# A change to a kernel

A Trainium2 kernel in Tile for eight cores. Each change is traced through the code before it is run; then its result is given, and at the end why.

## The inputs

From the reference program:

~~~python
D_MODEL = 1024
BATCH = 1
SEQ = 1024
DEPTH = 2
N_META = 16
BLOCK = 128
MLA_HEADS = 4
Q_LORA = 256
KV_LORA = 256
QK_NOPE = 128
QK_ROPE = 64
QK_HEAD = QK_NOPE + QK_ROPE
V_HEAD = 128
MLA_WIDTH = MLA_HEADS * V_HEAD
RET_HEADS = 4
RET_HEAD = 128
RET_WIDTH = RET_HEADS * RET_HEAD
MIX_WIDTH = MLA_WIDTH + RET_WIDTH
IN_SIZES = (Q_LORA, KV_LORA, QK_ROPE, RET_WIDTH, RET_WIDTH, RET_WIDTH, RET_WIDTH)
N_IN = sum(IN_SIZES)
D_FF = -(-(8 * D_MODEL) // (3 * 256)) * 256
ROPE_BASE = 10000.0
EPS = 1e-6
NEG_INF = -1e30
kernel_name = "hybrid_mla_retention_swiglu"
_drawn_inputs = setup_float32
def setup_float32(seed: int = 0) -> dict:
    key = jax.random.key(0)
    ks = jax.random.split(key, 20)
    def w(k, shape, fan_in):
        return jax.random.normal(k, shape, jnp.float32) * fan_in ** -0.5
    def gain(k, shape):
        return 1.0 + 0.02 * jax.random.normal(k, shape, jnp.float32)
    return {
        "x": jax.random.normal(ks[0], (BATCH, SEQ, D_MODEL), jnp.float32),
        "meta_tokens": jax.random.normal(ks[1], (N_META, D_MODEL), jnp.float32),
        "attn_norm_g": gain(ks[2], (DEPTH, D_MODEL)),
        "w_in": w(ks[3], (DEPTH, D_MODEL, N_IN), D_MODEL),
        "q_a_norm_g": gain(ks[4], (DEPTH, Q_LORA)),
        "w_q_b": w(ks[5], (DEPTH, Q_LORA, MLA_HEADS * QK_HEAD), Q_LORA),
        "kv_a_norm_g": gain(ks[6], (DEPTH, KV_LORA)),
        "w_kv_b": w(ks[7], (DEPTH, KV_LORA, MLA_HEADS * (QK_NOPE + V_HEAD)), KV_LORA),
        "q_norm_g": gain(ks[8], (DEPTH, QK_HEAD)),
        "k_norm_g": gain(ks[9], (DEPTH, QK_HEAD)),
        "mla_out_norm_g": gain(ks[10], (DEPTH, MLA_WIDTH)),
        "ret_norm_g": gain(ks[11], (DEPTH, RET_WIDTH)),
        "ret_norm_b": 0.02 * jax.random.normal(ks[12], (DEPTH, RET_WIDTH), jnp.float32),
        "w_out": w(ks[13], (DEPTH, MIX_WIDTH, D_MODEL), MIX_WIDTH),
        "ffn_norm_g": gain(ks[14], (DEPTH, D_MODEL)),
        "w_gate_up": w(ks[15], (DEPTH, D_MODEL, 2 * D_FF), D_MODEL),
        "w_down": w(ks[16], (DEPTH, D_FF, D_MODEL), D_FF),
    }
def setup_float32(seed=0):
    import zlib
    import numpy as np
    out = dict(_drawn_inputs(seed))
    spreads = {}
    factors = {'q_a_norm_g': 4.605,
     'q_norm_g': 4.995,
     'k_norm_g': 4.458,
     'mla_out_norm_g': 3.331,
     'ret_norm_g': 6.061,
     'ret_norm_b': 5.621,
     'ffn_norm_g': 3.393}
    for name, (base, spread) in spreads.items():
        noise = np.random.default_rng([zlib.crc32(name.encode()), seed]).standard_normal(out[name].shape)
        drawn = base * np.exp(spread * noise) if base else spread * noise
        out[name] = __import__('jax').numpy.asarray(drawn.astype(out[name].dtype))
    for name, factor in factors.items():
        out[name] = (out[name] * factor).astype(out[name].dtype)
    return out
def setup_inputs():
    return {k: jnp.asarray(v).astype(jnp.bfloat16) for k, v in setup_float32(0).items()}
~~~

## The kernel

This version passes the check below. Parts that the changes do not touch are left out, as marked.

~~~python
import ml_dtypes
import numpy as np
import concourse.bass as bass
import concourse.tile as tile
from concourse import mybir
F32 = mybir.dt.float32
BF = mybir.dt.bfloat16
FH = mybir.dt.float16
ACT = mybir.ActivationFunctionType
ALU = mybir.AluOpType
AX = mybir.AxisListType
ALL = ("core_a", "core_b", "hbm")
GROUPS = [list(range(8))]
T = 130
EPS = 1e-6
# ... lines 16 to 18 left out
def host_tables():
# ... lines 20 to 22 left out
    ks = 128.0 ** -0.5
    t = {}
    rope = np.zeros((8, 128, 4, T), np.float32)
# ... lines 26 to 32 left out
    for c in range(8):
# ... lines 34 to 36 left out
        rope[c, :, 0] = np.tile(np.cos(am).T, (4, 1))
        rope[c, :, 1] = np.tile(np.sin(am).T, (4, 1))
        rope[c, :, 2] = np.tile(np.cos(ar).T, (2, 1))
        rope[c, :, 3] = np.tile(np.sin(ar).T, (2, 1))
# ... lines 41 to 58 left out
    xi = np.broadcast_to(np.stack([np.exp((idx + 1) * lg[h]) for h in range(4)])[None], (128, 4, 128))
    zeta = np.stack([np.exp((127 - idx) * lg[h]) * ks for h in range(4)], 1)
# ... lines 61 to 67 left out
    def rot(D, n):
        m = np.zeros((128, 128))
        for b in range(n):
            for i in range(D // 2):
                m[b * D + i, b * D + i + D // 2] = -1.0
                m[b * D + i + D // 2, b * D + i] = 1.0
        return m
# ... lines 75 to 88 left out
def kernel(tc, ins, outs):
    nc = tc.nc
    V, S, G, P, SY = nc.vector, nc.scalar, nc.gpsimd, nc.tensor, nc.sync
    tabs = {k: nc.inline_tensor(np.ascontiguousarray(v), name="tab_" + k) for k, v in host_tables().items()}
# ... lines 93 to 95 left out
    with ExitStack() as st:
        cp = st.enter_context(tc.sbuf_pool(name="cst", bufs=1))
        wp = st.enter_context(tc.sbuf_pool(name="wts", bufs=1))
        ap_ = st.enter_context(tc.sbuf_pool(name="act", bufs=1))
        pp = st.enter_context(tc.psum_pool(name="ps", bufs=1))
        def mm(shape=(128, 512), dt=F32, n=None):
            return pp.tile(list(shape), dt, name="mm", tag="mm", bufs=4)
        def big(shape, dt=F32):
            return pp.tile(list(shape), dt, name="big", tag="big", bufs=2)
        SH = {"kh16": ("x16", 2), "rv16": ("x16", 2), "qh16": ("x16", 2), "rk_": ("rn", 1), "rqn": ("rn", 1), "sqn": ("sqn", 1),
              "sqn2": ("sqn", 1), "xt": ("b2k", 2), "mt": ("b2k", 2), "sq": ("b2k", 2), "om": ("b2k", 2), "hT": ("hg", 1), "identf": ("on", 2)}
        def act(name, shape, dt, bufs=1):
            tag, bufs = SH.get(name, (name, bufs))
# ... lines 109 to 126 stand in the diff
        V.memset(ga2[:], 0.0)
        gb = cp.tile([40, 128], BF, name="gb")
        off = {"k_norm_g": 8, "q_norm_g": 10}
        S.dma_start(out=ga2[0:4, 0:128], in_=ins["kv_a_norm_g"].rearrange("l (k p) -> (l k) p", p=128))
        SY.dma_start(out=ga2[8:10, 0:192], in_=ins["k_norm_g"][:, :])
        mats = cp.tile([128, 640], FH, name="mats")
        S.dma_start(out=mats[:], in_=tabs["mats"][:, :])
        pc = cp.tile([128, 164], F32, name="pc")
        G.dma_start(out=pc[:], in_=tabs["percore"][bass.ds(pid * 128, 128), :])
        mask = cp.tile([128, 1024], BF, name="mask")
# ... lines 137 to 143 stand in the diff
            G.dma_start(out=gb[r:r + k, :], in_=ins[n].rearrange("l (k p) -> (l k) p", p=128))
            off[n] = r
            r += k
        ident = mats[:, 0:128]
        r64T, r128T, dupT, rdupT = [mats[:, 128 * i:128 * i + 128] for i in range(1, 5)]
        o1024, o256, o1 = [ones[:, 128 * i:128 * i + 128] for i in range(3)]
        opar = [ones[:, 384 + 128 * i:512 + 128 * i] for i in range(2)]
        identb = ones[:, 640:768]
        dec = cst[:, 0:512]
# ... lines 153 to 181 stand in the diff
        V.memset(pmz2[:], 0.0)
        qmz = cp.tile([128, 3, 4, 32], FH, name="qmz")
        V.memset(qmz[:], 0.0)
        sz = cp.tile([128, 2, 128], FH, name="sz")
        V.memset(sz[:], 0.0)
        mallv = cp.tile([128, 512], FH, name="mallv")
# ... lines 188 to 193 stand in the diff
            w = {}
            win = ins["w_in"][l].rearrange("(k p) n -> p k n", p=128)
            wa = wp.tile([128, 8, 576], BF, name="wa", tag="wa", bufs=1)
            SY.dma_start(out=wa[:, :, 256:576], in_=win[:, :, 256:576])
            wkv = wp.tile([128, 2, 1024], BF, name="wkv", tag="wkv", bufs=1)
            SY.dma_start(out=wkv[:], in_=ins["w_kv_b"][l].rearrange("(k p) n -> p k n", p=128))
            SY.dma_start(out=wa[:, :, 0:256], in_=win[:, :, 0:256])
            wq = wp.tile([128, 2, 768], BF, name="wq", tag="wq", bufs=1)
            w["a"], w["kv"], w["q"] = wa, wkv, wq
            for i, nm in ((1, "rk"), (2, "rv"), (0, "rq"), (3, "rg")):
# ... lines 204 to 217 left out
        def fload(l, w):
# ... lines 219 to 231 left out
        def powm(o, i, eps):
            S.activation(o, i, ACT.Ln, bias=epsc[:, 0:1] if eps == EPS else epsc[:, 1:2])
            S.activation(o, o, ACT.Exp, scale=-0.5)
        GRP = ((0, 3), (3, 3), (6, 2))
        class Norm:
            def __init__(self, gain, TT):
# ... lines 238 to 240 left out
                self.ps = None
            def feed(self, a, n):
                TT = self.TT
                S.activation(self.sq[:, a:a + n, 0:TT], h[:, a:a + n, 0:TT], ACT.Square)
                if self.ps is None:
                    self.ps = mm([128, T])
                for k in range(a, a + n):
                    P.matmul(self.ps[:, 0:TT], o1024, self.sq[:, k, 0:TT], start=k == 0, stop=k == 7)
            def scale(self, a, n, eng):
                eng.tensor_tensor(self.hg[:, a:a + n, 0:self.TT], h[:, a:a + n, 0:self.TT],
# ... lines 251 to 256 stand in the diff
                for a in range(0, 6, 2):
                    V.tensor_tensor(hn[:, a:a + 2, 0:TT], self.hg[:, a:a + 2, 0:TT],
                                    bc(rs[:, 0:TT].unsqueeze(1), [128, 2, TT]), op=ALU.mult)
                for k in (6, 7):
                    V.scalar_tensor_tensor(hn[:, k, 0:TT], h[:, k, 0:TT], self.gain[:, k:k + 1], rs[:, 0:TT], op0=ALU.mult, op1=ALU.mult)
                return hn
        def lin(ps, w, c0, n, src, t0, t1):
# ... lines 264 to 277 stand in the diff
            hn = na.finish()
# ... lines 279 to 339 stand in the diff
                P.matmul(pvm[:], ckn[:, k, 128:130], wv[:, k, :, 128:256], start=k == 0, stop=k == 1)
            S.copy(mvsend[:], pvm[:])
            with tc.collective(replica_groups=GROUPS, shared_outs=[KT[:], VA[:], mallv[:]], sems=4, stream="kv") as cc:
                inc = []
                for j in range(2):
                    inc.append(cc.remote_dma_broadcast_einops(KT[:, j].rearrange("p r a t -> p r (a t)"),
                                                              ksend[:, j].rearrange("p a t -> p (a t)"),
                                                              remote_sem=cc.sems[j], repeat="R p f -> S p R f"))
                i3 = cc.remote_dma_broadcast_einops(mallv[0:16, :], mvsend[:], remote_sem=cc.sems[3], repeat="R p f -> S (R p) f")
                inc.append(cc.remote_dma_broadcast_einops(VA[:], vsend[:], remote_sem=cc.sems[2], repeat="R p f -> S p R f"))
                for j in range(2):
# ... lines 351 to 441 stand in the diff
                P.transpose(pv2[:, i, :], rv16[:, i, 0:128], ident)
            S.copy(rv[:], pv2[:])
            pm = mm([2, 8, 128], FH)
            for i in range(4):
# ... lines 446 to 451 stand in the diff
            usend = act("usend", [128, 512], FH)
            S.copy(usend[:], pu[:].rearrange("p a f -> p (a f)"))
            with tc.collective(replica_groups=GROUPS, shared_outs=[mall[:], UA[:]], sems=2, stream="u") as cc:
                i1 = cc.remote_dma_broadcast_einops(mall[0:16].rearrange("p a f -> p (a f)"), msend[:].rearrange("p a f -> p (a f)"),
                                                    remote_sem=cc.sems[0], repeat="R p f -> S (R p) f")
                i2 = cc.remote_dma_broadcast_einops(UA[:], usend[:], remote_sem=cc.sems[1], repeat="R p f -> S p R f")
# ... lines 458 to 491 stand in the diff
            smm = act("smm", [128, 4, 16], F32)
            nb = act("nb", [128, 4], F32)
            ssum = act("ssum", [128, 8], F32)
            oss = act("oss", [128, 8], F32)
            y = act("y", [128, 8, T], FH)
            hd = {}
            def metascores():
                psm_ = mm([128, 4, 16])
                for hh in range(4):
                    P.matmul(psm_[:, hh, :], qn[:, hh, 0:128], KT[:, hh // 2, :, hh % 2, 128:130], start=True, stop=False)
                    P.matmul(psm_[:, hh, :], qrz[:, hh, 0:128], KT[:, hh // 2, :, 2, 128:130], start=False, stop=True)
                V.tensor_reduce(mx[:], psm_[:], axis=AX.X, op=ALU.max)
                S.copy(smm[:], psm_[:])
            def scores(hh):
# ... lines 506 to 514 left out
            def probs(hh):
                pr_ = act("pr_", [128, 1024], FH, bufs=2)
                S.activation(pr_[:], hd["S", hh][:], ACT.Exp, bias=nb[:, hh:hh + 1], scale=sc, accum_out=ssum[:, hh:hh + 1])
                S.activation(pmz2[:, hh % 2, 0:16], smm[:, hh, :], ACT.Exp, bias=nb[:, hh:hh + 1], scale=sc, accum_out=ssum[:, 4 + hh:5 + hh])
                s_ = ssum[:, hh:hh + 1]
                G.tensor_tensor(s_, s_, ssum[:, 4 + hh:5 + hh], op=ALU.add)
                G.tensor_scalar(oss[:, 4 + hh:5 + hh], s_, s_, EPS, op0=ALU.mult, op1=ALU.mult)
                hd["P", hh] = pr_
            def turn(hh):
# ... lines 524 to 530 left out
                V.tensor_copy(out=ptm[:], in_=hd["X"][:, hh, :])
                hd["T", hh] = (pt, ptm)
            def values(hh):
                pt, ptm = hd["T", hh]
                po = hd["O"][:, hh, :]
                P.matmul(po, ptm[:], mallv[:, 128 * hh:128 * hh + 128], start=True, stop=False)
                for i in range(8):
                    P.matmul(po, pt[:, i, :], VA[:, i, 128 * hh:128 * hh + 128], start=False, stop=i == 7)
# ... lines 539 to 546 left out
            def onorm(hh):
                hd["N", hh] = rms_rows(hd["O"][:, hh, :], oss[:, 4 + hh:5 + hh], oss[:, hh:hh + 1], "on")
            def yout(hh):
                P.transpose(hd["X"][:, 4 + hh, :], hd["N", hh][:], ident)
                S.activation(y[:, hh, 0:128], hd["X"][:, 4 + hh, :], ACT.Copy, scale=GB[:, mo + hh:mo + hh + 1])
            def stack(src, nm):
                ps = mm([128, 128])
# ... lines 554 to 571 left out
            def metastate():
                kmz = act("kmz", [128, 4, 128], FH)
                G.tensor_tensor(kmz[:], mall[:, 0, :].rearrange("p (h d) -> p h d", h=4), bc(zeta[:, 4:8].unsqueeze(2), [128, 4, 128]), op=ALU.mult)
                pu0 = mm([128, 4, 128])
                for i in range(4):
                    P.matmul(pu0[:, i, :], kmz[:, i, :], mall[:, 1, 128 * i:128 * i + 128], start=True, stop=True)
                u0 = act("u0", [128, 4, 128], FH)
                S.copy(u0[:], pu0[:])
                return u0
            def state(u0):
                pst_ = mm([128, 4, 128])
                for i in range(4):
                    P.matmul(pst_[:, i, :], diag[:, i, :], u0[:, i, :], start=True, stop=False)
                    for c in range(8):
                        P.matmul(pst_[:, i, :], diag[:, 4 * c + 4 + i, :], UA[:, c, 128 * i:128 * i + 128], start=False, stop=c == 7)
                sst = act("sst", [128, 4, 128], FH)
                S.copy(sst[:], pst_[:])
                return sst
            def cross(sst):
                por = mm([128, 4, 128])
                for i in range(4):
                    P.matmul(por[:, i, :], srt[:, i, :], rv[:, i, :], start=True, stop=False)
                    P.matmul(por[:, i, :], qx[:, i, :], sst[:, i, :], start=False, stop=True)
                return gnorm(por, 4, "orn")
            def yret(orn):
                prT = mm([128, 4, 128], FH)
                for i in range(4):
                    P.transpose(prT[:, i, :], orn[:, i, :], ident)
                tt = act("tt", [128, 4, 128], F32)
                V.tensor_tensor(tt[:], prT[:], sg[:, :, 0:128], op=ALU.mult)
                V.tensor_tensor(y[:, 4:8, 0:128], tt[:], sgb[:, :, 0:128], op=ALU.add)
            def mq_scores():
                for i, src in enumerate((qn, qrz, qh)):
                    G.tensor_copy(out=qmz[:, i, :, 0:2], in_=src[:, :, 128:130])
                qm = [qmz[:, i].rearrange("p h i -> p (h i)") for i in range(3)]
# ... lines 607 to 615 left out
                sume = act("sume", [128, 3], F32)
# ... lines 617 to 620 left out
            def mq_ret(qm):
# ... lines 622 to 630 left out
            def mq_out():
# ... lines 632 to 636 left out
                pom = mm([128, 2, 128])
# ... lines 638 to 640 left out
            def mq_norm(pom, sume):
                onm = rms_rows(pom[:, 0, :], sume[:, 1:2], sume[:, 2:3], "onm")
                orm = gnorm(pom[:, 1:2, :], 1, "orm")
                return onm, orm
            def mq_y(onm, orm):
                pmT = mm([128, 2, 128], FH)
                P.transpose(pmT[:, 0, :], onm[:], ident)
                P.transpose(pmT[:, 1, :], orm[:, 0, :], ident)
                v0 = pmT[:, 0, :].rearrange("p (h i) -> p h i", h=4)
                v1 = pmT[:, 1, :].rearrange("p (h i) -> p h i", h=4)
                V.tensor_tensor(y[:, 0:4, 128:130], v0[:, :, 0:2], bc(GB[:, mo:mo + 4].unsqueeze(2), [128, 4, 2]), op=ALU.mult)
# ... lines 652 to 719 stand in the diff
                    nf.scale(o0, n, (G, V)[g])
            hf = nf.finish()
            aa = act("aa", [128, 22, T], BF)
            for i in range(11):
                pg = mm([128, 2, T])
                pu_ = mm([128, 2, T])
                for j in range(2):
                    lin(pg[:, j, 0:TQ], w["g%d" % i], 128 * j, 128, hf, 0, TQ)
                for j in range(2):
                    lin(pu_[:, j, 0:TQ], w["g%d" % i], 256 + 128 * j, 128, hf, 0, TQ)
                th = act("th", [128, 2, T], F32, bufs=2)
# ... lines 731 to 734 left out
            if first:
                pre = S.preload_act_table_set("natural_log_exp_and_others")
                tc.add_manual_dep(pre.ins, last_tanh.ins.name, mybir.DependencyInfo(mybir.DependencyClass.NoSync, mybir.DependencyReason.DATA),
                                  reason="table order")
                w2 = wload(1)
                na = Norm(GN[:, 8:16], T)
                pg3 = acc3()
                def down(g, ks):
                    o0, n = GRP[g]
                    for k in ks:
# ... lines 745 to 759 stand in the diff
                        na.scale(o0, n, (G, V)[g])
                w = w2
        identf = act("identf", [128, 128], F32)
        V.tensor_copy(out=identf[:], in_=identb)
        hT = act("hT", [128, 1024], F32)
        for a in range(2):
# ... lines 766 to 768 left out
            S.copy(hT[:, 512 * a:512 * a + 512], pf[:].rearrange("p a f -> p (a f)"))
# ... lines 770 to 789 left out
~~~

## The check

Each version is built for the chip and then run in the instruction-level simulator with its race detector on. The run must end, and the outputs must be finite and agree with the reference within bounds. A version can fail by a data race, a semaphore race, a deadlock, NaN or inf, wrong values, a read of memory that it has not written, or a refusal by the build. The simulator fills memory that was never written with NaN and refuses most reads of bytes that still belong to an earlier tile. Tile gives a tile its slot at its first write; tiles of one tag take their slots in the order in which the code first writes them, while other ready work may be reordered; a deadlock over slots is found when the kernel is built.

## Change 1, to the kernel above

~~~diff
--- before.py
+++ after.py
@@ -109,18 +109,25 @@
             return ap_.tile(list(shape), dt, name=name, tag=tag, bufs=bufs)
         def bc(ap, shape):
             return ap.to_broadcast(list(shape))
-        S.preload_act_table_set("natural_log_exp_and_others")
+        st.enter_context(tc.manual_schedule(engines={mybir.EngineType.PE, mybir.EngineType.Activation, mybir.EngineType.DVE}))
+        ones = cp.tile([128, 768], BF, name="ones")
+        S.dma_start(out=ones[:], in_=tabs["ones"][:, :])
+        xt = act("xt", [128, 1024], BF)
+        SY.dma_start(out=xt[:], in_=ins["x"][0])
+        dum = cp.tile([128, 512], BF, name="dum")
+        V.memset(dum[:], 0.0)
         epsc = cp.tile([128, 2], F32, name="epsc")
         V.memset(epsc[:, 0:1], EPS)
         V.memset(epsc[:, 1:2], 192 * EPS)
-        xt = act("xt", [128, 1024], BF)
-        SY.dma_start(out=xt[:], in_=ins["x"][0])
-        ones = cp.tile([128, 768], BF, name="ones")
-        S.dma_start(out=ones[:], in_=tabs["ones"][:, :])
+        def warm(n):
+            pw = mm([128, 512])
+            for i in range(n):
+                P.matmul(pw[:], dum[:, 0:128], dum[:], start=True, stop=True)
         ga1 = cp.tile([16, 128], BF, name="ga1")
         SY.dma_start(out=ga1[:], in_=ins["attn_norm_g"].rearrange("l (k p) -> (l k) p", p=128))
         mt = act("mt", [2, 1024], BF)
         S.dma_start(out=mt[:], in_=ins["meta_tokens"][:, :])
+        S.preload_act_table_set("natural_log_exp_and_others")
         rope = cp.tile([128, 4, T], F32, name="rope")
         G.dma_start(out=rope[:].rearrange("p a t -> p (a t)"), in_=tabs["rope"][bass.ds(pid * 128, 128), :])
         ga2 = cp.tile([12, 256], BF, name="ga2")
@@ -137,7 +144,6 @@
         G.dma_start(out=mask[:], in_=tabs["mask"][bass.ds(pid * 128, 128), :])
         S.dma_start(out=ga2[4:8, 0:128], in_=ins["q_a_norm_g"].rearrange("l (k p) -> (l k) p", p=128))
         S.dma_start(out=ga2[10:12, 0:192], in_=ins["q_norm_g"][:, :])
-        V.tensor_copy(out=ga2[:, 192:256], in_=ga2[:, 128:192])
         cst = cp.tile([128, 1544], FH, name="cst")
         r = 0
         for n, k in (("mla_out_norm_g", 8), ("ret_norm_g", 8), ("ret_norm_b", 8), ("ffn_norm_g", 16)):
@@ -153,29 +159,6 @@
         xi = cst[:, 512:1024]
         reph = cst[:, 1032:1544]
         mmask, mdec = pc[:, 36:100], pc[:, 100:164]
-        h = cp.tile([128, 8, T], F32, name="h")
-        pst = mm([128, 8, 128], BF)
-        for k in range(8):
-            P.transpose(pst[:, k, :], xt[:, k * 128:(k + 1) * 128], identb)
-        V.tensor_copy(out=h[:, :, 0:128], in_=pst[:])
-        psm = mm([128, 8, 2], BF)
-        for k in range(8):
-            P.transpose(psm[:, k, :], mt[:, k * 128:(k + 1) * 128], identb[0:2, 0:2])
-        V.tensor_copy(out=h[:, :, 128:130], in_=psm[:])
-        gs = {}
-        def gains(nm, g_, n, w_=1):
-            gf = cp.tile([128, w_, n], F32, name=nm + "f")
-            pg = mm([128, w_, n], BF)
-            for i in range(w_):
-                P.transpose(pg[:, i], g_[:, 128 * i:128 * i + 128], identb[0:n, 0:n])
-            V.tensor_copy(out=gf[:], in_=pg[:])
-            return gf[:].rearrange("p w n -> p (w n)")
-        GN = gains("ga1", ga1, 16)
-        zeta = cp.tile([128, 8], F32, name="zeta")
-        diag = cp.tile([128, 36, 128], FH, name="diag")
-        def late_consts():
-            for i in range(36):
-                V.tensor_scalar(diag[:, i, :], ident, pc[:, i:i + 1], None, op0=ALU.mult)
         qrz = cp.tile([128, 4, T], FH, name="qrz")
         V.memset(qrz[:], 0.0)
         pmz2 = cp.tile([128, 2, 128], FH, name="pmz2")
@@ -188,6 +171,30 @@
         G.memset(mallv[:], 0.0)
         mall = cp.tile([128, 2, 512], FH, name="mall")
         G.memset(mall[:], 0.0)
+        zeta = cp.tile([128, 8], F32, name="zeta")
+        diag = cp.tile([128, 36, 128], FH, name="diag")
+        def gains(nm, g_, n, w_=1):
+            gf = cp.tile([128, w_, n], F32, name=nm + "f")
+            pg = mm([128, w_, n], BF)
+            for i in range(w_):
+                P.transpose(pg[:, i], g_[:, 128 * i:128 * i + 128], identb[0:n, 0:n])
+            V.tensor_copy(out=gf[:], in_=pg[:])
+            return gf[:].rearrange("p w n -> p (w n)")
+        def diags(a, b):
+            for i in range(a, b):
+                V.tensor_scalar(diag[:, i, :], ident, pc[:, i:i + 1], None, op0=ALU.mult)
+        h = cp.tile([128, 8, T], F32, name="h")
+        warm(5)
+        psm = mm([128, 8, 2], BF)
+        pst = [mm([128, 4, 128], BF), mm([128, 4, 128], BF)]
+        for k in range(8):
+            P.transpose(pst[k // 4][:, k % 4, :], xt[:, k * 128:(k + 1) * 128], identb)
+        for k in range(8):
+            P.transpose(psm[:, k, :], mt[:, k * 128:(k + 1) * 128], identb[0:2, 0:2])
+        V.tensor_copy(out=h[:, 0:4, 0:128], in_=pst[0][:])
+        S.copy(h[:, 4:8, 0:128], pst[1][:])
+        V.tensor_copy(out=h[:, :, 128:130], in_=psm[:])
+        GN = gains("ga1", ga1, 16)
         def ring(name, shape, tag="ring", bufs=7):
             return wp.tile(list(shape), BF, name=name, tag=tag, bufs=bufs)
         def wload(l):
@@ -251,6 +258,7 @@
                                 bc(self.gain[:, a:a + n].unsqueeze(2), [128, n, self.TT]), op=ALU.mult)
             def finish(self):
                 TT = self.TT
+                warm(4)
                 hn = act("hn", [128, 8, T], FH)
                 rs = act("rs", [128, T], F32)
                 powm(rs[:, 0:TT], self.ps[:, 0:TT], EPS)
@@ -264,14 +272,13 @@
             for k in range(8):
                 P.matmul(ps, w[:, k, c0:c0 + n], src[:, k, t0:t1], start=k == 0, stop=k == 7)
         na = Norm(GN[:, 0:8], T)
-        for a in (0, 4):
-            na.feed(a, 4)
+        w = wload(0)
+        na.feed(0, 4)
+        na.feed(4, 4)
+        warm(3)
         na.scale(0, 3, V)
         na.scale(3, 3, V)
-        w = wload(0)
-        GA = gains("ga2", ga2, 12, 2)
         S.dma_start(out=cst[:], in_=tabs["cst"][:, :])
-        V.tensor_copy(out=zeta[:], in_=cst[:, 1024:1032])
         for l in range(2):
             first = l == 0
             TQ = T if first else 128
@@ -279,61 +286,98 @@
             KT = wp.tile([128, 2, 8, 3, T], FH, name="KT", tag="kt", bufs=1)
             VA = wp.tile([128, 8, 512], FH, name="VA", tag="vu", bufs=2)
             UA = wp.tile([128, 8, 512], FH, name="UA", tag="vu", bufs=2)
-            pkv = mm([128, 3, T])
-            for i in range(2):
-                lin(pkv[:, i, :], w["a"], 256 + 128 * i, 128, hn, 0, T)
-            lin(pkv[0:64, 2, :], w["a"], 512, 64, hn, 0, T)
+            ko, qo = off["k_norm_g"], off["q_norm_g"]
+            go, bo = off["ret_norm_g"] + 4 * l, off["ret_norm_b"] + 4 * l
+            def two(t, j, TT):
+                return t[:, j, 0:2 * T].rearrange("p (a t) -> p a t", a=2)[:, :, 0:TT]
+            def linear(w_, nm_, TT, js, pb):
+                for j in js:
+                    for i in range(2):
+                        lin(two(pb, j, TT)[:, i], w_[nm_], 256 * j + 128 * i, 128, hn, 0, TT)
             sqk = act("sqk", [128, 3, T], BF)
-            S.activation(sqk[:, 0:2, :], pkv[:, 0:2, :], ACT.Square)
-            pss = mm([128, T])
-            for k in range(2):
-                P.matmul(pss[:], o256, sqk[:, k, :], start=k == 0, stop=k == 1)
+            sqq = act("sqq", [128, 2, T], BF)
+            ckn = act("ckn", [128, 2, T], FH)
+            cqn = act("cqn", [128, 2, T], FH)
+            kpe = act("kpe", [64, T], FH)
             rkv = act("rkv", [128, T], F32)
-            powm(rkv[:], pss[:], EPS)
-            S.activation(sqk[0:64, 2, :], pkv[0:64, 2, :], ACT.Square)
-            ckn = act("ckn", [128, 2, T], FH)
-            for k in range(2):
-                V.scalar_tensor_tensor(ckn[:, k, :], pkv[:, k, :], GA[:, 2 * l + k:2 * l + k + 1], rkv[:],
-                                       op0=ALU.mult, op1=ALU.mult)
-            ko = off["k_norm_g"]
-            kpe = act("kpe", [64, T], FH)
-            V.tensor_scalar(kpe[:], pkv[0:64, 2, :], GA[0:64, 12 + ko + l:13 + ko + l], None, op0=ALU.mult)
+            rq_ = act("rq_", [128, T], F32)
             ksend = act("ksend", [128, 2, 3, T], FH)
             vsend = act("vsend", [128, 512], FH)
             msend = act("msend", [2, 2, 512], FH)
             mvsend = act("mvsend", [2, 512], FH)
             rk_ = act("rk_", [128, 4, T], F32)
             sqn = act("sqn", [128, 4, T], BF)
+            rqn = act("rqn", [128, 4, T], F32)
+            sqn2 = act("sqn2", [128, 4, T], BF)
+            sqr = act("sqr", [128, 2, T], BF)
+            qn = act("qn", [128, 4, T], FH)
+            qr16 = act("qr16", [128, 2, T], FH)
+            kr = act("kr", [128, 2, T], F32)
+            krr = act("krr", [128, T], F32)
+            kh = act("kh", [128, 4, T], FH)
+            qh = act("qh", [128, 4, T], FH)
+            kh16 = act("kh16", [128, 4, T], FH)
+            rv16 = act("rv16", [128, 4, T], FH)
+            pkv = mm([128, 3, T])
+            for i in range(2):
+                lin(pkv[:, i, :], w["a"], 256 + 128 * i, 128, hn, 0, T)
+            lin(pkv[0:64, 2, :], w["a"], 512, 64, hn, 0, T)
+            S.activation(sqk[:, 0:2, :], pkv[:, 0:2, :], ACT.Square)
+            if first:
+                V.tensor_copy(out=ga2[:, 192:256], in_=ga2[:, 128:192])
+                GA = gains("ga2", ga2, 12, 2)
+            V.tensor_scalar(kpe[:], pkv[0:64, 2, :], GA[0:64, 12 + ko + l:13 + ko + l], None, op0=ALU.mult)
+            pcq = mm([128, 2, T])
+            for i in range(2):
+                lin(pcq[:, i, 0:TQ], w["a"], 128 * i, 128, hn, 0, TQ)
+            pss = mm([128, T])
+            for k in range(2):
+                P.matmul(pss[:], o256, sqk[:, k, :], start=k == 0, stop=k == 1)
+            powm(rkv[:], pss[:], EPS)
+            S.activation(sqk[0:64, 2, :], pkv[0:64, 2, :], ACT.Square)
+            S.activation(sqq[:, :, 0:TQ], pcq[:, :, 0:TQ], ACT.Square)
+            for k in range(2):
+                V.scalar_tensor_tensor(ckn[:, k, :], pkv[:, k, :], GA[:, 2 * l + k:2 * l + k + 1], rkv[:], op0=ALU.mult, op1=ALU.mult)
+            prd = mm([128, 2, T])
+            P.matmul(prd[:, 0, :], dupT[0:64, :], kpe[:], start=True, stop=True)
+            P.matmul(prd[:, 1, :], rdupT[0:64, :], kpe[:], start=True, stop=True)
+            for i in range(2):
+                V.tensor_tensor(kr[:, i, :], prd[:, i, :], rope[:, i, :], op=ALU.mult)
+            V.tensor_tensor(krr[:], kr[:, 0, :], kr[:, 1, :], op=ALU.add)
+            prk = big([128, 2, 512])
+            if first:
+                warm(2)
+            else:
+                linear(w, "rk", T, (0,), prk)
+            pss2 = mm([128, T])
+            for k in range(2):
+                P.matmul(pss2[:, 0:TQ], o256, sqq[:, k, 0:TQ], start=k == 0, stop=k == 1)
+            powm(rq_[:, 0:TQ], pss2[:, 0:TQ], EPS)
+            for k in range(2):
+                V.scalar_tensor_tensor(cqn[:, k, 0:TQ], pcq[:, k, 0:TQ], GA[:, 4 + 2 * l + k:5 + 2 * l + k], rq_[:, 0:TQ],
+                                       op0=ALU.mult, op1=ALU.mult)
             pk = big([128, 2, 512])
             for j in range(2):
                 for i in range(2):
                     hh = 2 * j + i
                     for k in range(2):
-                        P.matmul(pk[:, j, i * T:i * T + T], w["kv"][:, k, hh * 256:hh * 256 + 128], ckn[:, k, :], start=k == 0, stop=k == 1)
-                S.activation(sqn[:, 2 * j:2 * j + 2, :], pk[:, j, 0:2 * T].rearrange("p (a t) -> p a t", a=2), ACT.Square)
-            prd = mm([128, 2, T])
-            P.matmul(prd[:, 0, :], dupT[0:64, :], kpe[:], start=True, stop=True)
-            P.matmul(prd[:, 1, :], rdupT[0:64, :], kpe[:], start=True, stop=True)
-            kr = act("kr", [128, 2, T], F32)
-            V.tensor_tensor(kr[:, 0, :], prd[:, 0, :], rope[:, 0, :], op=ALU.mult)
-            V.tensor_tensor(kr[:, 1, :], prd[:, 1, :], rope[:, 1, :], op=ALU.mult)
-            krr = act("krr", [128, T], F32)
-            V.tensor_tensor(krr[:], kr[:, 0, :], kr[:, 1, :], op=ALU.add)
+                        P.matmul(two(pk, j, T)[:, i], w["kv"][:, k, hh * 256:hh * 256 + 128], ckn[:, k, :], start=k == 0, stop=k == 1)
+                S.activation(sqn[:, 2 * j:2 * j + 2, :], two(pk, j, T), ACT.Square)
+            wv = w["kv"][:, :, :].rearrange("p k (h c) -> p k h c", h=4)
+            pv = mm([128, 512])
+            for k in range(2):
+                P.matmul(pv[:], ckn[:, k, 0:128], wv[:, k, :, 128:256], start=k == 0, stop=k == 1)
             for j in range(2):
                 psk = mm([128, 2, T])
                 for i in range(2):
                     P.matmul(psk[:, i, :], o1, sqn[:, 2 * j + i, :], start=True, stop=False)
                     P.matmul(psk[:, i, :], o1[0:64, :], sqk[0:64, 2, :], start=False, stop=True)
                 powm(rk_[:, 2 * j:2 * j + 2, :], psk[:], 192 * EPS)
-                V.scalar_tensor_tensor(ksend[:, j, 0:2, :], pk[:, j, 0:2 * T].rearrange("p (a t) -> p a t", a=2), GA[:, ko + l:ko + l + 1],
+                V.scalar_tensor_tensor(ksend[:, j, 0:2, :], two(pk, j, T), GA[:, ko + l:ko + l + 1],
                                        rk_[:, 2 * j:2 * j + 2, :], op0=ALU.mult, op1=ALU.mult)
                 for p_ in range(2):
                     sl = slice(64 * p_, 64 * p_ + 64)
                     V.tensor_tensor(ksend[sl, j, 2, :], krr[sl, :], rk_[sl, 2 * j + p_, :], op=ALU.mult)
-            wv = w["kv"][:, :, :].rearrange("p k (h c) -> p k h c", h=4)
-            pv = mm([128, 512])
-            for k in range(2):
-                P.matmul(pv[:], ckn[:, k, 0:128], wv[:, k, :, 128:256], start=k == 0, stop=k == 1)
             S.copy(vsend[:], pv[:])
             pvm = mm([2, 512])
             for k in range(2):
@@ -351,91 +395,60 @@
                     cc.wait_inc(cc.sems[j], inc[j], acquire=[KT[:, j]])
                 cc.wait_inc(cc.sems[3], i3, acquire=[mallv[:]])
                 cc.wait_inc(cc.sems[2], inc[2], acquire=[VA[:]])
-            pcq = mm([128, 2, T])
-            for i in range(2):
-                lin(pcq[:, i, 0:TQ], w["a"], 128 * i, 128, hn, 0, TQ)
-            qo = off["q_norm_g"]
-            sqq = act("sqq", [128, 2, T], BF)
-            S.activation(sqq[:, :, 0:TQ], pcq[:, :, 0:TQ], ACT.Square)
-            pss = mm([128, T])
-            for k in range(2):
-                P.matmul(pss[:, 0:TQ], o256, sqq[:, k, 0:TQ], start=k == 0, stop=k == 1)
-            rq_ = act("rq_", [128, T], F32)
-            powm(rq_[:, 0:TQ], pss[:, 0:TQ], EPS)
-            cqn = act("cqn", [128, 2, T], FH)
-            for k in range(2):
-                V.scalar_tensor_tensor(cqn[:, k, 0:TQ], pcq[:, k, 0:TQ], GA[:, 4 + 2 * l + k:5 + 2 * l + k], rq_[:, 0:TQ],
-                                       op0=ALU.mult, op1=ALU.mult)
             pqr = mm([128, 2, T])
             for j in range(2):
                 for k in range(2):
                     P.matmul(pqr[:, j, 0:TQ], w["q"][:, k, 512 + 128 * j:640 + 128 * j], cqn[:, k, 0:TQ], start=k == 0, stop=k == 1)
-            sqr = act("sqr", [128, 2, T], BF)
             S.activation(sqr[:, :, 0:TQ], pqr[:, :, 0:TQ], ACT.Square)
-            rqn = act("rqn", [128, 4, T], F32)
-            qn = act("qn", [128, 4, T], FH)
-            sqn2 = act("sqn2", [128, 4, T], BF)
             pq = big([128, 2, 512])
             for j in range(2):
-                pqj = pq[:, j, 0:2 * T].rearrange("p (a t) -> p a t", a=2)
                 for i in range(2):
                     hh = 2 * j + i
                     for k in range(2):
-                        P.matmul(pqj[:, i, 0:TQ], w["q"][:, k, hh * 128:hh * 128 + 128], cqn[:, k, 0:TQ], start=k == 0, stop=k == 1)
-                S.activation(sqn2[:, 2 * j:2 * j + 2, 0:TQ], pqj[:, :, 0:TQ], ACT.Square)
+                        P.matmul(two(pq, j, TQ)[:, i], w["q"][:, k, hh * 128:hh * 128 + 128], cqn[:, k, 0:TQ], start=k == 0, stop=k == 1)
+                S.activation(sqn2[:, 2 * j:2 * j + 2, 0:TQ], two(pq, j, TQ), ACT.Square)
+            linear(w, "rk", T, (0, 1) if first else (1,), prk)
+            for j in range(2):
+                S.copy(kh16[:, 2 * j:2 * j + 2, :], two(prk, j, T))
+            def rot(src, j, TT):
+                pr = mm([128, 2, T])
+                for i in range(2):
+                    P.matmul(pr[:, i, 0:TT], r128T, src[:, 2 * j + i, 0:TT], start=True, stop=True)
+                return pr
+            def rope_out(o, ps, pr, j, TT, eng):
+                t1 = act("t1", [128, 2, T], F32, bufs=2)
+                t2 = act("t2", [128, 2, T], F32, bufs=2)
+                V.tensor_tensor(t1[:, :, 0:TT], ps, bc(rope[:, 2:3, 0:TT], [128, 2, TT]), op=ALU.mult)
+                V.tensor_tensor(t2[:, :, 0:TT], pr[:, :, 0:TT], bc(rope[:, 3:4, 0:TT], [128, 2, TT]), op=ALU.mult)
+                eng.tensor_tensor(o[:, 2 * j:2 * j + 2, 0:TT], t1[:, :, 0:TT], t2[:, :, 0:TT], op=ALU.add)
+            prv = big([128, 2, 512])
+            for j in range(2):
+                pr = rot(kh16, j, T)
+                rope_out(kh, two(prk, j, T), pr, j, T, V)
+            for j in range(2):
                 psq = mm([128, 2, T])
                 for i in range(2):
                     P.matmul(psq[:, i, 0:TQ], o1, sqn2[:, 2 * j + i, 0:TQ], start=True, stop=False)
                     P.matmul(psq[:, i, 0:TQ], opar[i], sqr[:, j, 0:TQ], start=False, stop=True)
                 powm(rqn[:, 2 * j:2 * j + 2, 0:TQ], psq[:, :, 0:TQ], 192 * EPS)
-                V.scalar_tensor_tensor(qn[:, 2 * j:2 * j + 2, 0:TQ], pqj[:, :, 0:TQ], GA[:, qo + l:qo + l + 1],
+            linear(w, "rv", T, (0,), prv)
+            S.copy(rv16[:, 0:2, :], two(prv, 0, T))
+            for j in range(2):
+                V.scalar_tensor_tensor(qn[:, 2 * j:2 * j + 2, 0:TQ], two(pq, j, TQ), GA[:, qo + l:qo + l + 1],
                                        rqn[:, 2 * j:2 * j + 2, 0:TQ], op0=ALU.mult, op1=ALU.mult)
-            qr16 = act("qr16", [128, 2, T], FH)
             for p_ in range(2):
                 sl = slice(64 * p_, 64 * p_ + 64)
                 V.scalar_tensor_tensor(qr16[sl, :, 0:TQ], pqr[sl, :, 0:TQ], GA[sl, 12 + qo + l:13 + qo + l], rqn[sl, p_::2, 0:TQ],
                                        op0=ALU.mult, op1=ALU.mult)
-            prt = mm([128, 2, T])
-            for j in range(2):
-                P.matmul(prt[:, j, 0:TQ], r64T, qr16[:, j, 0:TQ], start=True, stop=True)
-            t1 = act("t1", [128, 2, T], F32, bufs=2)
-            t2 = act("t2", [128, 2, T], F32, bufs=2)
-            V.tensor_tensor(t1[:, :, 0:TQ], qr16[:, :, 0:TQ], bc(rope[:, 0:1, 0:TQ], [128, 2, TQ]), op=ALU.mult)
-            V.tensor_tensor(t2[:, :, 0:TQ], prt[:, :, 0:TQ], bc(rope[:, 1:2, 0:TQ], [128, 2, TQ]), op=ALU.mult)
-            for p_ in range(2):
-                sl = slice(64 * p_, 64 * p_ + 64)
-                V.tensor_tensor(qrz[sl, p_::2, 0:TQ], t1[sl, :, 0:TQ], t2[sl, :, 0:TQ], op=ALU.add)
-            def rope_ret(wt, nm, TT):
-                xr = act(nm + "16", [128, 4, T], FH)
-                o = act(nm, [128, 4, T], FH)
-                pb = big([128, 2, 512])
-                for j in range(2):
-                    ps = pb[:, j, 0:2 * T].rearrange("p (a t) -> p a t", a=2)
-                    for i in range(2):
-                        lin(ps[:, i, 0:TT], wt, 256 * j + 128 * i, 128, hn, 0, TT)
-                    S.copy(xr[:, 2 * j:2 * j + 2, 0:TT], ps[:, :, 0:TT])
-                    pr = mm([128, 2, T])
-                    for i in range(2):
-                        P.matmul(pr[:, i, 0:TT], r128T, xr[:, 2 * j + i, 0:TT], start=True, stop=True)
-                    t1 = act("t1", [128, 2, T], F32, bufs=2)
-                    t2 = act("t2", [128, 2, T], F32, bufs=2)
-                    V.tensor_tensor(t1[:, :, 0:TT], ps[:, :, 0:TT], bc(rope[:, 2:3, 0:TT], [128, 2, TT]), op=ALU.mult)
-                    V.tensor_tensor(t2[:, :, 0:TT], pr[:, :, 0:TT], bc(rope[:, 3:4, 0:TT], [128, 2, TT]), op=ALU.mult)
-                    (G if nm == "qh" else V).tensor_tensor(o[:, 2 * j:2 * j + 2, 0:TT], t1[:, :, 0:TT], t2[:, :, 0:TT], op=ALU.add)
-                return o
-            kh = rope_ret(w["rk"], "kh", T)
-            rv16 = act("rv16", [128, 4, T], FH)
-            pb = big([128, 2, 512])
-            for j in range(2):
-                ps = pb[:, j, 0:2 * T].rearrange("p (a t) -> p a t", a=2)
-                for i in range(2):
-                    lin(ps[:, i, :], w["rv"], 256 * j + 128 * i, 128, hn, 0, T)
-                S.copy(rv16[:, 2 * j:2 * j + 2, :], ps)
+            linear(w, "rv", T, (1,), prv)
+            S.copy(rv16[:, 2:4, :], two(prv, 1, T))
             kz = act("kz", [128, 4, 128], FH)
             rv = act("rv", [128, 4, 128], FH)
             pkt = mm([128, 4, 128], FH)
             for i in range(4):
                 P.transpose(pkt[:, i, :], kh[:, i, 0:128], ident)
+            if first:
+                V.tensor_copy(out=zeta[:], in_=cst[:, 1024:1032])
             V.tensor_tensor(kz[:], pkt[:], bc(zeta[:, 0:4].unsqueeze(2), [128, 4, 128]), op=ALU.mult)
             pv2 = mm([128, 4, 128], FH)
             for i in range(4):
@@ -446,6 +459,8 @@
                 P.transpose(pm[:, i, :], kh[:, i, 128:130], ident)
                 P.transpose(pm[:, 4 + i, :], rv16[:, i, 128:130], ident)
             S.copy(msend[:].rearrange("p a f -> p (a f)"), pm[:].rearrange("p a f -> p (a f)"))
+            prq = big([128, 2, 512])
+            linear(w, "rq", TQ, (0,), prq)
             pu = mm([128, 4, 128])
             for i in range(4):
                 P.matmul(pu[:, i, :], kz[:, i, :], rv[:, i, :], start=True, stop=True)
@@ -458,34 +473,51 @@
                 cc.wait_inc(cc.sems[0], i1, acquire=[mall[:]])
                 cc.wait_inc(cc.sems[1], i2, acquire=[UA[:]])
             fload(l, w)
+            prt = mm([128, 2, T])
+            for j in range(2):
+                P.matmul(prt[:, j, 0:TQ], r64T, qr16[:, j, 0:TQ], start=True, stop=True)
+            t1 = act("t1", [128, 2, T], F32, bufs=2)
+            t2 = act("t2", [128, 2, T], F32, bufs=2)
+            V.tensor_tensor(t1[:, :, 0:TQ], qr16[:, :, 0:TQ], bc(rope[:, 0:1, 0:TQ], [128, 2, TQ]), op=ALU.mult)
+            V.tensor_tensor(t2[:, :, 0:TQ], prt[:, :, 0:TQ], bc(rope[:, 1:2, 0:TQ], [128, 2, TQ]), op=ALU.mult)
+            for p_ in range(2):
+                sl = slice(64 * p_, 64 * p_ + 64)
+                V.tensor_tensor(qrz[sl, p_::2, 0:TQ], t1[sl, :, 0:TQ], t2[sl, :, 0:TQ], op=ALU.add)
+            linear(w, "rq", TQ, (1,), prq)
+            qh16 = act("qh16", [128, 4, T], FH)
+            for j in range(2):
+                S.copy(qh16[:, 2 * j:2 * j + 2, 0:TQ], two(prq, j, TQ))
+            prg = big([128, 2, 512])
+            linear(w, "rg", TQ, (0,), prg)
+            for j in range(2):
+                pr = rot(qh16, j, TQ)
+                rope_out(qh, two(prq, j, TQ), pr, j, TQ, G)
+            qx = act("qx", [128, 4, 128], FH)
+            G.tensor_tensor(qx[:], qh[:, :, 0:128], xi.rearrange("p (h t) -> p h t", h=4), op=ALU.mult)
+            linear(w, "rg", TQ, (1,), prg)
+            sg = act("sg", [128, 4, T], F32)
+            sgb = act("sgb", [128, 4, T], F32)
+            for j in range(2):
+                V.tensor_scalar(sg[:, 2 * j:2 * j + 2, 0:TQ], two(prg, j, TQ), -40.0, None, op0=ALU.max)
             if first:
                 GB = gains("gb", gb, 40)
-                late_consts()
-            qh = rope_ret(w["rq"], "qh", TQ)
-            qx = act("qx", [128, 4, 128], FH)
-            G.tensor_tensor(qx[:], qh[:, :, 0:128], xi.rearrange("p (h t) -> p h t", h=4), op=ALU.mult)
+                diags(0, 36)
+            def silu_gate():
+                for j in range(2):
+                    th = act("th", [128, 2, T], F32, bufs=2)
+                    sj = sg[:, 2 * j:2 * j + 2, 0:TQ]
+                    S.activation(th[:, :, 0:TQ], sj, ACT.Exp, scale=-1.0)
+                    S.activation(th[:, :, 0:TQ], th[:, :, 0:TQ], ACT.Ln, bias=1.0)
+                    S.activation(th[:, :, 0:TQ], th[:, :, 0:TQ], ACT.Exp, scale=-1.0)
+                    G.tensor_tensor(sj, th[:, :, 0:TQ], sj, op=ALU.mult)
+                G.tensor_tensor(sgb[:, :, 0:TQ], sg[:, :, 0:TQ], bc(GB[:, bo:bo + 4].unsqueeze(2), [128, 4, TQ]), op=ALU.mult)
+                G.tensor_tensor(sg[:, :, 0:TQ], sg[:, :, 0:TQ], bc(GB[:, go:go + 4].unsqueeze(2), [128, 4, TQ]), op=ALU.mult)
+            silu_gate()
             psr = mm([128, 4, 128])
             for i in range(4):
                 P.matmul(psr[:, i, :], kh[:, i, 0:128], qh[:, i, 0:128], start=True, stop=True)
             srt = act("srt", [128, 4, 128], FH)
             V.tensor_tensor(srt[:], psr[:], dec.rearrange("p (h t) -> p h t", h=4), op=ALU.mult)
-            sg = act("sg", [128, 4, T], F32)
-            go, bo = off["ret_norm_g"] + 4 * l, off["ret_norm_b"] + 4 * l
-            pb = big([128, 2, 512])
-            for j in range(2):
-                ps = pb[:, j, 0:2 * T].rearrange("p (a t) -> p a t", a=2)
-                for i in range(2):
-                    lin(ps[:, i, 0:TQ], w["rg"], 256 * j + 128 * i, 128, hn, 0, TQ)
-                th = act("th", [128, 2, T], F32, bufs=2)
-                sj = sg[:, 2 * j:2 * j + 2, 0:TQ]
-                V.tensor_scalar(sj, ps[:, :, 0:TQ], -40.0, None, op0=ALU.max)
-                S.activation(th[:, :, 0:TQ], sj, ACT.Exp, scale=-1.0)
-                S.activation(th[:, :, 0:TQ], th[:, :, 0:TQ], ACT.Ln, bias=1.0)
-                S.activation(th[:, :, 0:TQ], th[:, :, 0:TQ], ACT.Exp, scale=-1.0)
-                G.tensor_tensor(sj, th[:, :, 0:TQ], sj, op=ALU.mult)
-            sgb = act("sgb", [128, 4, T], F32)
-            G.tensor_tensor(sgb[:, :, 0:TQ], sg[:, :, 0:TQ], bc(GB[:, bo:bo + 4].unsqueeze(2), [128, 4, TQ]), op=ALU.mult)
-            G.tensor_tensor(sg[:, :, 0:TQ], sg[:, :, 0:TQ], bc(GB[:, go:go + 4].unsqueeze(2), [128, 4, TQ]), op=ALU.mult)
             sc = float(192.0 ** 0.5)
             mo = off["mla_out_norm_g"] + 4 * l
             mx = act("mx", [128, 4], F32)
@@ -652,68 +684,67 @@
                 tm = act("tm", [128, 4, 2], F32)
                 V.tensor_tensor(tm[:], v1[:, :, 0:2], sg[:, :, 128:130], op=ALU.mult)
                 V.tensor_tensor(y[:, 4:8, 128:130], tm[:], sgb[:, :, 128:130], op=ALU.add)
-            with tc.manual_schedule(engines={mybir.EngineType.PE, mybir.EngineType.Activation, mybir.EngineType.DVE}):
-                metascores()
-                scores(0)
-                scores(1)
-                probs(0)
-                if first:
-                    qm, sume = mq_scores()
-                hd["X"] = mm([128, 8, 128], FH)
-                hd["O"] = mm([128, 4, 128])
-                turn(0)
-                probs(1)
-                scores(2)
-                values(0)
-                turn(1)
-                onorm(0)
-                probs(2)
-                scores(3)
-                u0 = metastate()
-                values(1)
-                yout(0)
-                if first:
-                    mq_ret(qm)
-                turn(2)
-                onorm(1)
-                probs(3)
-                sst = state(u0)
-                values(2)
-                yout(1)
-                orn = cross(sst)
-                turn(3)
-                onorm(2)
-                values(3)
-                yout(2)
-                yret(orn)
-                if first:
-                    pom = mq_out()
-                    onorm(3)
-                    onm, orm = mq_norm(pom, sume)
-                else:
-                    onorm(3)
+            metascores()
+            scores(0)
+            scores(1)
+            probs(0)
+            if first:
+                qm, sume = mq_scores()
+            hd["X"] = mm([128, 8, 128], FH)
+            hd["O"] = mm([128, 4, 128])
+            turn(0)
+            probs(1)
+            scores(2)
+            values(0)
+            turn(1)
+            onorm(0)
+            probs(2)
+            scores(3)
+            u0 = metastate()
+            values(1)
+            yout(0)
+            if first:
+                mq_ret(qm)
+            turn(2)
+            onorm(1)
+            probs(3)
+            sst = state(u0)
+            values(2)
+            yout(1)
+            orn = cross(sst)
+            turn(3)
+            onorm(2)
+            values(3)
+            yout(2)
+            yret(orn)
+            if first:
+                pom = mq_out()
+                onorm(3)
+                onm, orm = mq_norm(pom, sume)
+            else:
+                onorm(3)
             def acc3():
                 pa, pb = big([128, 2, 512]), big([128, 2, 512])
                 return [(pa[:, 0], pa[:, 1], pb[:, 0])[g][:, 0:3 * T].rearrange("p (a t) -> p a t", a=3) for g in range(3)]
             nf = Norm(GB[:, off["ffn_norm_g"] + 8 * l:off["ffn_norm_g"] + 8 * l + 8], TQ)
             pg3 = acc3()
             order = (4, 5, 6, 7, 0, 1, 2, 3)
-            def wout(ks):
-                for g, (o0, n) in enumerate(GRP):
+            def wout(ks, gs=(0, 1, 2)):
+                for g in gs:
+                    o0, n = GRP[g]
                     for k in ks:
                         for i in range(n):
                             oc = o0 + i
                             wt = w["o0"][:, k - 4] if k >= 4 else w["o1"][:, k]
                             P.matmul(pg3[g][:, i, 0:TQ], wt[:, 128 * oc:128 * oc + 128], y[:, k, 0:TQ], start=k == 4 and i == 0, stop=k == 3 and i == n - 1)
-            with tc.manual_schedule(engines={mybir.EngineType.PE}):
-                if first:
-                    mq_y(onm, orm)
-                wout(order[0:4])
-                wout(order[4:7])
-                yout(3)
-            with tc.manual_schedule(engines={mybir.EngineType.PE}):
-                wout(order[7:8])
+            if first:
+                mq_y(onm, orm)
+            wout(order[0:4])
+            wout(order[4:7])
+            warm(2)
+            yout(3)
             for g, (o0, n) in enumerate(GRP):
+                wout(order[7:8], (g,))
                 V.tensor_tensor(h[:, o0:o0 + n, 0:TQ], h[:, o0:o0 + n, 0:TQ], pg3[g][:, 0:n, 0:TQ], op=ALU.add)
                 nf.feed(o0, n)
                 if g < 2:
@@ -745,15 +776,13 @@
                         for i in range(n):
                             P.matmul(pg3[g][:, i, :], w["d%d" % (k // 4)][:, k % 4, 128 * (o0 + i):128 * (o0 + i) + 128], aa[:, k, :],
                                      start=k == 0 and i == 0, stop=k == 21 and i == n - 1)
-                with tc.manual_schedule(engines={mybir.EngineType.PE}):
-                    for g in range(3):
-                        down(g, range(1))
+                for g in range(3):
+                    down(g, range(1))
                 for k in range(1, 16):
                     for g in range(3):
                         down(g, range(k, k + 1))
                 for g, (o0, n) in enumerate(GRP):
-                    with tc.manual_schedule(engines={mybir.EngineType.PE}):
-                        down(g, range(16, 22))
+                    down(g, range(16, 22))
                     V.scalar_tensor_tensor(h[:, o0:o0 + n, :], pg3[g][:, 0:n, :], 0.5, h[:, o0:o0 + n, :], op0=ALU.mult, op1=ALU.add)
                     na.feed(o0, n)
                     if g < 2:
~~~

### Trace

1. The diff, in order.
- Setup: `tc.manual_schedule` for PE, Activation and DVE over everything; new SBUF tile `dum` (1 KiB per partition); new `warm(n)` taking an `mm` bank; `ones` and `xt` loaded earlier.
- The `ga2` half copy, the `zeta` copy and the `diag` build move. `pst` becomes two tiles, and the second is copied to `h` by ScalarE.
- `finish` gains `warm(4)`; `wload(0)` moves ahead of the feeds.
- Projections are reordered, with `big` tiles `prk`, `pk`, `pq`, `prv`, `prq`, `prg`; small tiles are created earlier.
- The `qrz` rope moves behind `fload`; the silu gate splits from its clamp.
- Inner manual scopes go. The last `wout` runs group by group, with `warm(2)` before `yout(3)`.

2. Setup. `V.memset(dum[:], 0.0)` covers all 512 columns before `P.matmul(pw[:], dum[:, 0:128], dum[:], ...)`. The output is 512 fp32, one bank, and nothing reads it. Both operands are SBUF bf16, which is legal. The first `mm` writes go `pw`, `pst[0]`, `pst[1]`, `psm`: four slots. `psm` is created before `pst` but written after it, and the slot follows the write. `GN`'s bank then reuses `pw`. `h` gets columns 0:128 in chunks 0:4 by VectorE and 4:8 by ScalarE, and 128:130 by VectorE, so all 8×130 columns are written before `feed`. The two copies read different banks. Closed.

3. Moved small reads. Does `GA` exist before `kpe`? `V.tensor_copy(out=ga2[:, 192:256], in_=ga2[:, 128:192])` comes after the memset and all `ga2` loads. `GA = gains(...)` is the next line, then `kpe` reads it. Layer 1 keeps the Python name. `zeta` is copied under `if first` directly before `kz`, after the `cst` DMA. `GB` and `diags(0, 36)` come before `silu_gate()`, `state` and `yout`. `go` and `bo` use only `off` keys filled in setup. Closed by those lines.

4. `big` slots, layer 0 (two slots of two banks). `prk` is created first, but `warm(2)` runs in its place, so the first writes are `pk`, `pq`, `prk`, `prv`, `prq`, `prg`.
- `prk` needs `pk` gone: its last reader is the `ksend` STT, earlier in the code.
- `prv` at `linear(w, "rv", T, (0,), prv)`: `pq` is still to be read by `qn`, but `prk` was last read by `rope_out(kh, ...)`, earlier. Even if `pq`'s slot were required, `qn` needs only `rqn`, from `psq` matmuls ahead of `prv` on TensorE, so no cycle forms.
- `prq` follows `qn`; `prg` follows `S.copy(rv16[:, 2:4, :], ...)`.

5. `big` slots, layer 1. `linear(w, "rk", T, (0,), prk)` now writes first: `prk`, `pk`. Both slots of layer 0's down accumulators were drained by the `h` update. `pq` then needs `pk`, freed by `ksend`, whose `psk` matmuls precede `pq` on TensorE. `prk` half 1 is written after `pq`. A group left half done? Half 0 is bank 0 and half 1 is bank 1; each `lin` runs k=0..7 to its end before the next `lin` starts in that bank. The Trainium skill's PSUM page says a first matmul clears written bits for the whole bank, not data, so finished columns stand.

6. `mm` slots (four), in program order. `pkv`, the `GA` bank, `pcq`, `pss`; then `prd` takes `GA`'s or the old norm's bank. With `pkv`, `pcq`, `pss`, `prd` live, `warm(2)` needs one back: `pss` is freed by the Ln of `powm(rkv...)`, `pkv` by `ckn`; neither waits for later TensorE work. `pss2` is served the same way. Later `pcq` falls at `cqn`; then `pv`, `psk`, `psk`, `pvm` fill four. `pqr` needs a `psk`, freed by `powm`. With `pqr` held to `qr16`, the banks are `pqr`, rot 0, rot 1, `psq` 0; `psq` 1 takes rot 0, freed by `rope_out`'s `t2`. No first write waits on a reader later in code.

7. Shared SBUF tags. `x16` has two slots: `kh16`, `rv16`, `qh16`; `qh16` replaces `kh16`, whose rot matmuls are earlier, and `rv16` is read by `pv2` and `pm` transposes before that anyway. `rn` has one: `rk_` is last read by `ksend[sl, j, 2, :]`, before `rqn` is written by the `psq` `powm`. `sqn` has one: the `psk` matmuls read `sqn` before `sqn2` is written. The early `act(...)` calls for all of these take no slot, since the slot comes at first write. Closed.

8. Banks shared by two readers. `pkv` is read by ScalarE (`sqk[0:64, 2]`) and VectorE (`ckn`), and `prk` by ScalarE (`kh16`) and VectorE (`t1`). The PSUM page of the Trainium skill calls read against read on one bank a collision. Tile orders every same-bank pair of two engines within a tensor, and the trace order follows the manual order, so those edges cannot oppose it. Each VectorE multiply in `rope_out` has one PSUM input; its add reads only `t1` and `t2` in SBUF. `silu_gate` on GpSimd reads `sg`, `th` and `GB`, all SBUF. Closed.

9. Collectives. Could a core's "u" send depend on its own "u" wait? `usend` comes from `kz` and `rv`, with `kh` summed on VectorE (`rope_out(kh, ..., V)`). The `qh` adds on GpSimd come after the waits. `KT` and `VA` are first read in `metascores` and `values`. Sems and waits are unchanged. Closed.

10. Sequential ScalarE and its DMA issue. Could a ScalarE DMA wait for a ring slot whose readers need later ScalarE work? `fload(l, w)` stands before `S.copy(qh16...)`, on which `rot(qh16, ...)` waits, ahead of `linear(w, "rg", TQ, (1,), prg)`. A ScalarE-issued load there that needed the `rg` slot would be a cycle. The bodies of `fload` and most of `wload` are left out; printed weight loads use `SY`. Open, without a printed fault.

11. Tail. `wout(order[0:4])` starts k=4; `order[4:7]` is 0, 1, 2; `wout(order[7:8], (g,))` adds k=3 with stop for each g. Every k is added once per group. `yout(3)` writes `y[:, 3]` before it. The group banks differ, so g=1's matmul does not meet the read of g=0. `warm(2)` takes one bank beside `hd["X"]`; `hd["O"]` was last read by `onorm(3)`. The table preload's dependency on `last_tanh` agrees with program order.

12. Weighing. Every printed slot, operand and producer closes. The riskiest new access is `prv`'s first write while `pq` is still to be read by `qn`; it closes because `rope_out(kh, two(prk, j, T), ...)` stands earlier and frees `prk`. What remains is the unseen DMA queue in `fload` under the in-order ScalarE, and 1 KiB of added SBUF. The forecast is a pass, with a deadlock as the runner-up.

Verdict before the run: it passes the check (chance of passing: 78 in 100).

### Result

The version passed the check.

## Why change 1 passed

A near version deadlocked:

~~~text
concourse.bass_interp.DeadlockException: Deadlock detected!
Tile big_510 (needed by I-511, InstMatmult from kernel.py::273) is waiting for a slot of tag 'big' (without tag= or offset=, a tile's tag is its name) of pool 'ps' (bufs=2); all of that tag's slots are held by big_339, big_483.
Tile wg2_406 (needed by I-407, InstDMACopy from kernel.py::230) is waiting for a slot of tag 'ring' of pool 'wts' (bufs=7); all of that tag's slots are held by wg0_400, wg1_403, wo0_211, wo1_213, wrg_209, wrq_207, wrv_205.
Tile wg5_415 (needed by I-416, InstDMACopy from kernel.py::230) is waiting for a slot of tag 'kt' of pool 'wts' (bufs=1); all of that tag's slots are held by KT_247.
[cut]
~~~

From that version to this one (the hunks that bear on the fault; 4 others are left out):

~~~diff
--- before.py
+++ after.py
@@ -423,4 +422,8 @@
                 V.tensor_tensor(t2[:, :, 0:TT], pr[:, :, 0:TT], bc(rope[:, 3:4, 0:TT], [128, 2, TT]), op=ALU.mult)
                 eng.tensor_tensor(o[:, 2 * j:2 * j + 2, 0:TT], t1[:, :, 0:TT], t2[:, :, 0:TT], op=ALU.add)
+            prv = big([128, 2, 512])
+            for j in range(2):
+                pr = rot(kh16, j, T)
+                rope_out(kh, two(prk, j, T), pr, j, T, V)
             for j in range(2):
                 psq = mm([128, 2, T])
@@ -429,10 +432,6 @@
                     P.matmul(psq[:, i, 0:TQ], opar[i], sqr[:, j, 0:TQ], start=False, stop=True)
                 powm(rqn[:, 2 * j:2 * j + 2, 0:TQ], psq[:, :, 0:TQ], 192 * EPS)
-            prv = big([128, 2, 512])
             linear(w, "rv", T, (0,), prv)
             S.copy(rv16[:, 0:2, :], two(prv, 0, T))
-            for j in range(2):
-                pr = rot(kh16, j, T)
-                rope_out(kh, two(prk, j, T), pr, j, T, V)
             for j in range(2):
                 V.scalar_tensor_tensor(qn[:, 2 * j:2 * j + 2, 0:TQ], two(pq, j, TQ), GA[:, qo + l:qo + l + 1],
~~~

The likeliest place to break is `prv`, the next `big` tile after `pq` and `prk` in a tag with `bufs=2`. Its first write is the TensorE matmul in `linear(w, "rv", T, (0,), prv)`, and it needs `prk` or `pq` released. `prk` is last read by the `t1` multiplies of `rope_out(kh, two(prk, j, T), pr, j, T, V)`; the second of them stands on VectorE behind the first `t2` multiply, which needs `pr` from `rot(kh16, j, T)` on TensorE. `pq` is last read by the `qn` multiplies, whose operand is `two(pq, j, TQ)` and which stand behind `rope_out` on VectorE. The manual schedule of PE and DVE keeps each engine in code order.

This version issues `rot` and `rope_out` before `linear(w, "rv", T, (0,), prv)`, so both slots can fall free.

The near version put that `linear` first. TensorE then stopped at `prv`'s matmul, `rot` stayed behind it, VectorE stopped at `t2`, and neither slot was released. The message shows it: `big_510`, needed by a matmul, waits while `big_339` and `big_483` hold the tag; these are likely `prv`, `prk` and `pq`. The waiting `wg2_406` and `wg5_415` are likely consequences: their slots are held by weights and `KT` that later work reads. The slot rule comes from the message, the in-order rule from the code's schedule.

On a chip. No chip run of this version is shown, and a pass in the simulator leaves that open.

The trace in hindsight. Steps 4 and 12 decided it: "`rope_out(kh, two(prk, j, T), ...)` stands earlier and frees `prk`" is the line that differs from the near version. One claim in step 4 is false: "`qn` needs only `rqn`". On VectorE `qn` also stands behind `rope_out`, which needs `rot`. The near version had `psq` ahead of `prv` as well and still kept both slots held, so that fallback would not have closed the case alone. Step 10 rested on left-out `fload` and `wload` lines and stayed open; the pass settles that doubt for this order of lines.

To carry over. When projections are reordered under a manual schedule of TensorE and VectorE, check for each first write into a full PSUM tag that the readers freeing a slot, and whatever those readers wait for or stand behind on their own engine, are issued before that write.
